# A change to a kernel

A Trainium2 kernel in raw Bass. Each change is traced through the code before it is run; then its result is given, and at the end why.

## The inputs

From the reference program:

~~~python
D_MODEL = 1024
BATCH = 1
SEQ = 512
DEPTH = 2
DEC_BATCH = 1
DEC_SEQ = 32
PAST_LEN = 128
CHUNK = 64
Q_BLOCK = 128
N_A_LAYERS = DEPTH // 2
N_B_LAYERS = DEPTH - N_A_LAYERS
SB_HEAD_DIM = 64
SB_HEADS = D_MODEL // SB_HEAD_DIM
SB_WIDTH = SB_HEADS * SB_HEAD_DIM
MLA_NOPE = 128
MLA_ROPE = 64
MLA_V = 128
MLA_QK = MLA_NOPE + MLA_ROPE
MLA_HEADS = D_MODEL // MLA_V
MLA_WIDTH = MLA_HEADS * MLA_V
KV_LORA = D_MODEL // 2
Q_LORA = D_MODEL // 2
ROPE_THETA = 10000.0
EPS = 1e-6
NEG_BIG = -1e30
kernel_name = "sb_mla_yoco_stream_step"
_drawn_inputs = setup_inputs
def setup_inputs(seed: int = 0) -> dict:
    key = jax.random.key(seed)
    ks = iter(jax.random.split(key, 32))
    def nrm(shape, scale=1.0):
        return jax.random.normal(next(ks), shape, jnp.float32) * scale
    def gain(shape):
        return 1.0 + 0.1 * nrm(shape)
    d = D_MODEL
    return {
        "x_prompt": nrm((BATCH, SEQ, d)),
        "x_sample": nrm((DEC_BATCH, DEC_SEQ, d)),
        "cache_sb_k": nrm((N_A_LAYERS, DEC_BATCH, PAST_LEN, SB_HEADS, SB_HEAD_DIM)),
        "cache_sb_v": nrm((N_A_LAYERS, DEC_BATCH, PAST_LEN, SB_HEADS, SB_HEAD_DIM)),
        "cache_mla_latent": nrm((DEC_BATCH, PAST_LEN, KV_LORA)),
        "cache_mla_kpe": nrm((DEC_BATCH, PAST_LEN, MLA_ROPE)),
        "g_pre_a": gain((N_A_LAYERS, d)),
        "w_in_a": nrm((N_A_LAYERS, d, 4 * SB_WIDTH), d ** -0.5),
        "g_q_a": gain((N_A_LAYERS, SB_HEAD_DIM)),
        "g_k_a": gain((N_A_LAYERS, SB_HEAD_DIM)),
        "w_o_a": nrm((N_A_LAYERS, SB_WIDTH, d), SB_WIDTH ** -0.5),
        "g_kv": gain((d,)),
        "w_kv_a": nrm((d, KV_LORA + MLA_ROPE), d ** -0.5),
        "g_kv_a": gain((KV_LORA,)),
        "g_kpe": gain((MLA_ROPE,)),
        "w_kv_b": nrm((KV_LORA, MLA_HEADS * (MLA_NOPE + MLA_V)), KV_LORA ** -0.5),
        "g_knope": gain((MLA_NOPE,)),
        "g_pre_b": gain((N_B_LAYERS, d)),
        "w_in_b": nrm((N_B_LAYERS, d, Q_LORA + MLA_WIDTH), d ** -0.5),
        "g_qa": gain((N_B_LAYERS, Q_LORA)),
        "w_q_b": nrm((N_B_LAYERS, Q_LORA, MLA_HEADS * MLA_QK), Q_LORA ** -0.5),
        "g_qn": gain((N_B_LAYERS, MLA_NOPE)),
        "g_qp": gain((N_B_LAYERS, MLA_ROPE)),
        "w_o_b": nrm((N_B_LAYERS, MLA_WIDTH, d), MLA_WIDTH ** -0.5),
        "g_final": gain((d,)),
    }
def setup_inputs(seed=0):
    import zlib
    import numpy as np
    out = dict(_drawn_inputs(seed))
    spreads = {}
    factors = {'g_q_a': 3.416, 'g_knope': 8.0, 'g_pre_b': 5.516, 'g_qa': 8.0, 'g_qn': 8.0, 'g_qp': 8.0}
    for name, (base, spread) in spreads.items():
        noise = np.random.default_rng([zlib.crc32(name.encode()), seed]).standard_normal(out[name].shape)
        drawn = base * np.exp(spread * noise) if base else spread * noise
        out[name] = __import__('jax').numpy.asarray(drawn.astype(out[name].dtype))
    for name, factor in factors.items():
        out[name] = (out[name] * factor).astype(out[name].dtype)
    return out
~~~

## The kernel

This version passes the check below. Parts that the changes do not touch are left out, as marked.

~~~python
from contextlib import ExitStack
import numpy as np
import concourse.bass as bass
from concourse import mybir
F32 = mybir.dt.float32
F32R = mybir.dt.float32r
BF16 = mybir.dt.bfloat16
ALU = mybir.AluOpType
ACT = mybir.ActivationFunctionType
AX = mybir.AxisListType
P = 128
D = 1024
KD = D // P
SEQ, SMP, PAST = 512, 32, 128
NT = SEQ // P
TT = NT + 1
TOK = SEQ + SMP
HALF = TOK // 2
HA = SEQ // 2
FLAT = KD * TOK + P - SMP
HD = 64
NP = D // P
# ... lines 23 to 27 left out
NOPE, ROPE, VD = 128, 64, 128
QK = NOPE + ROPE
QR = 2 * NOPE + 4 * ROPE
# ... lines 31 to 33 left out
KEYS = TOK + PAST
SKEY = SMP + PAST
# ... lines 36 to 39 left out
LB = KV + ROPE - LA
# ... lines 41 to 43 left out
for _g in range(G_D, G_OB):
    COLS[_g] = KL * WD
UA = 1 + 2 * NT
UNIT_A = [None] + [(h, i) for i in reversed(range(NT)) for h in range(2)]
OA = 1 + NT
CA = NT + 2
# ... lines 50 to 72 stand in the diff
ORDER = [NT] + list(range(NT))
UNIT_D = [None] + [(h, i) for h in range(2) for i in reversed(range(NT))]
CHUNKS = [("B", NT)] + [(w, t) for t in range(NT) for w in "QK"] + [("K", TT)]
CD = len(CHUNKS)
CHUNK_D = {s: n for n, s in enumerate(CHUNKS)}
TURN = {"B": "Z", "Q": "X", "K": "Y"}
# ... lines 79 to 83 left out
PE_D = [chunk(0), ("P", TT), chunk(1), ("S", 0), ("S", 1), turn(0), chunk(2), ("T", 0), ("S", 2),
        ("T", 1), turn(1), chunk(3), ("O", 0), ("S", 3), ("T", 2), turn(2), chunk(4), ("S", 4), ("T", 3),
        chunk(5), turn(3), ("T", 4), ("S", 5), ("O", 1), turn(4), chunk(6), ("S", 6), ("T", 5), turn(5), chunk(7), ("S", 7),
        ("T", 6), turn(6), ("S", 8), chunk(8), ("T", 7), ("T", 8), turn(7), chunk(9), turn(8), ("O", 2)]
ACT_D = [chunk(0), ("P", TT), chunk(1), ("S", 0), turn(0), ("S", 1), chunk(2), ("T", 0), ("V", 0), ("W", 0),
         ("S", 2), ("T", 1), turn(1), chunk(3), ("S", 3), ("T", 2), turn(2), ("W", 1), ("V", 1), chunk(4), ("S", 4),
         ("T", 3), chunk(5), turn(3), ("T", 4), ("W", 2), ("S", 5), ("V", 2), turn(4), chunk(6), ("T", 5), ("S", 6),
         turn(5), chunk(7), ("T", 6), ("S", 7), turn(6), ("S", 8), ("W", 3), ("V", 3), chunk(8), ("T", 7), ("T", 8),
         turn(7), chunk(9), turn(8)]
DVE_D = [chunk(0), ("N", 0), ("S", 0), chunk(1), ("R", 0), ("S", 1), ("N", 1), ("R", 1), chunk(2), ("S", 2), ("N", 2),
         ("W", 0), ("R", 2), chunk(3), ("O", 0), ("S", 3), ("N", 3), ("R", 3), chunk(4), ("S", 4), ("N", 4), ("R", 4),
         ("W", 1), chunk(5), ("S", 5), ("N", 5), ("R", 5), ("O", 1), ("W", 2), chunk(6), ("S", 6), ("N", 6), ("R", 6),
         chunk(7), ("S", 7), ("S", 8), ("N", 7), ("R", 7), ("R", 8), chunk(8), ("N", 8), ("W", 3), chunk(9), ("N", 9),
         ("O", 2)]
FILL_D = []
for _j in range(CD):
    FILL_D.append(chunk(_j))
    if _j:
        FILL_D.append(("N", _j - 1))
    if _j > 2:
        FILL_D.append(turn(_j - 3))
    if _j in (2, 4, 6, 8):
        FILL_D.append(("V", _j // 2 - 1))
    if _j in (5, 7, 8, 9):
        FILL_D.append(("W", (5, 7, 8, 9).index(_j)))
FILL_D += [("N", CD - 1), turn(CD - 3), turn(CD - 2)]
LAST_D = [("P", TT),
          ("S", 0), ("R", 0), ("H", 0), ("S", 1), ("R", 1), ("H", 1), ("T", 0), ("S", 2), ("R", 2),
          ("E", 0), ("H", 2), ("T", 1), ("O", 0), ("S", 3), ("R", 3), ("E", 1), ("H", 3), ("T", 2), ("U", 0),
          ("S", 4), ("R", 4), ("E", 2), ("F", 0), ("H", 4), ("T", 3), ("S", 5), ("R", 5), ("E", 3),
          ("F", 1), ("H", 5), ("T", 4), ("S", 6), ("R", 6), ("O", 1), ("E", 4), ("T", 5), ("S", 7),
          ("R", 7), ("E", 5), ("F", 2), ("T", 6), ("S", 8), ("R", 8), ("F", 3), ("T", 7), ("H", 6), ("F", 4),
          ("F", 5), ("T", 8), ("W", 0), ("E", 6), ("F", 6), ("O", 2)]
MX = sum(w == "X" for w, _ in PE_A[:PE_A.index(("M", 0))])
# ... lines 118 to 123 left out
AHEAD = {"C", "M", "G", "X", "Z", "Q", "K", "Y", "N", "B", "V"}
def order_d(p, step):
    return FILL_D if p < 0 else step if p + 1 < MP else LAST_D
def rope_tables():
    half = ROPE // 2
# ... lines 129 to 131 left out
    pos[SEQ:TOK] = PAST + np.arange(SMP)
# ... lines 133 to 135 left out
def build(nc, a, out, scratch):
# ... lines 137 to 152 left out
    with ExitStack() as ctx:
# ... lines 154 to 168 left out
        ident = keep("ident", [P, P])
# ... lines 170 to 172 left out
        g_qk = keep("g_qk", [P, 2, 2, HD])
# ... lines 174 to 176 left out
        g_kp = keep("g_kp", [P, ROPE])
# ... lines 178 to 180 left out
        cos_t = keep("cos_t", [P, TT, ROPE // 2])
        sin_t = keep("sin_t", [P, TT, ROPE])
        hs, o = alias("hs", [P, KD, SMP], o_rope)
        g_s, _ = alias("g_s", [P, 2, HD], o)
# ... lines 185 to 188 left out
        sq_pe = keep("sq_pe", [P, ROPE])
        o_pe = at[0]
        pe_tmp = keep("pe_tmp", [P, 3, ROPE])
        g_heads = alias("g_heads", [P, NOPE], o_pe + 4 * ROPE)[0]
        wts2 = alias("wts2", [P, 2, 2 * SMP], o_pe - 4 * ROPE)[0]
# ... lines 194 to 212 left out
        gt_f = alias("gt_f", [P, KD * TOK], o_gt)[0]
        x_in, _ = alias("x_in", [P, TT, D], o_gt)
# ... lines 215 to 218 left out
        smpn, o = alias("smpn", [P, 2, P], o)
# ... lines 220 to 224 left out
        vc, o = alias("vc", [P, 2, P], o)
        kct, o = alias("kct", [P, 2, SKEY], o)
        sgate, o = alias("sgate", [P, 2, TOK], o)
        dump_x, og = alias("dump_x", [P, D], o)
        g_rows, _ = alias("g_rows", [3 * KD, P], og)
        wt, o = alias("wt", [P, 2, NT, 2, P], o)
        wts, o = alias("wts", [P, 2, 2 * SMP], o)
# ... lines 232 to 237 left out
        seen_s, o = alias("seen_s", [P, SKEY], o, BF16)
# ... lines 239 to 241 left out
        x2, o = alias("x2", [P, TT, D], o_s)
        xn, o = alias("xn", [P, TT, D], o)
        dump, _ = alias("dump", [P, D], o)
# ... lines 245 to 248 left out
        kpet, o_d = alias("kpet", [P, SKEY], o)
# ... lines 250 to 254 left out
        g_lat, o = alias("g_lat", [P, KV], max(o, o_s + 8 * TT * D + 4 * D))
# ... lines 256 to 261 left out
        sg_flat, o = alias("sg", [P, NH * TOK], o)
# ... lines 263 to 265 left out
        q2n, o = alias("q2n", [P, 2, 2, TOK], o_ht)
        q2s, o = alias("q2s", [P, 2, SMP], o)
        k2t, o = alias("k2t", [P, 2, 2, KEYS], o)
        o_k2t = o
        wt2, o = alias("wt2", [P, NT, SEQ], o)
        pe_tmp2, o = alias("pe_tmp2", [P, 3, 2 * ROPE], o)
# ... lines 272 to 283 left out
        g_fin, _ = alias("g_fin", [P, D], o)
        x2e, o = alias("x2e", [P, NT, D], o_ht)
        assert o <= o_k2t
        dump2, o = alias("dump2", [P, D], o)
# ... lines 288 to 292 left out
        bank = [ctx.enter_context(nc.psum_tensor(f"bank{b}", [P, 512], F32)) for b in range(8)]
        XTB = [(bank[4], bank[5]), (bank[2], bank[3])]
        LAB, QAB = [bank[2], bank[0], bank[1]], [bank[1], bank[0]]
        PRJ, SCR, TRB, OUT, XB = bank[0:2], bank[2:4], bank[4:6], bank[6], bank[7]
        def sem(name):
            return ctx.enter_context(nc.semaphore(name))
# ... lines 299 to 303 left out
        s_x_in = [sem(f"s_x_in{i}") for i in range(TT)]
        s_rope_d = sem("s_rope_d")
        s_rows_d = sem("s_rows_d")
        s_const_d = sem("s_const_d")
        s_normed = sem("s_normed")
        s_kout = sem("s_kout")
# ... lines 310 to 315 stand in the diff
        s_x2sum = sem("s_x2sum")
        s_x2out = sem("s_x2out")
        s_ct = sem("s_ct")
        s_latc = sem("s_latc")
        s_latn = sem("s_latn")
        s_kper = sem("s_kper")
# ... lines 322 to 431 left out
        def acol(t, k, tile, width=TOK):
            return t[:, k * width + tile * P:k * width + tile * P + P]
        def row_tiles(g, j, slot, cols):
            m, n = gain_row(g)
            for K in range(j * KD // PIECES, (j + 1) * KD // PIECES):
                c = slice(K * n, (K + 1) * n)
                yield whi[slot][:, c], wlo[slot][:, c], raw[:, c], g_col[:, m, K:K + 1]
        def sample_gated(k):
            c = k * TOK + SEQ
            return gt_f[:, bass.ds(c, SMP)]
# ... lines 442 to 456 left out
        def _(sp):
# ... lines 458 to 504 left out
            def cache_pair(q, par):
                sp.dma_start(kc[:, par, :], ck[:, bass.ds(q * P, P)]).then_inc(s_kcd[par], 16)
                sp.dma_start(vc[:, par, :], cv[:, bass.ds(q * P, P)]).then_inc(s_vcd[par], 16)
# ... lines 508 to 520 left out
            for dst, src in [
# ... lines 522 to 527 left out
                    (g_s[0:SMP, 0, :], a["g_q_a"].to_broadcast([SMP, HD])),
                    (g_s[0:SMP, 1, :], a["g_q_a"].to_broadcast([SMP, HD])),
                    (g_s[SMP:2 * SMP, 0, :], a["g_k_a"].to_broadcast([SMP, HD])),
                    (g_s[SMP:2 * SMP, 1, :], a["g_k_a"].to_broadcast([SMP, HD])),
                    (g_kn[:, :], a["g_knope"].rearrange("(a n) -> a n", a=1).to_broadcast([P, NOPE])),
                    (g_kp[:, :], a["g_kpe"].rearrange("(a n) -> a n", a=1).to_broadcast([P, ROPE]))]:
# ... lines 534 to 537 left out
            def outputs(q, par):
# ... lines 539 to 544 left out
                sp.dma_start(ko_s[:, cols], smpn[SMP:2 * SMP, par, :]).then_inc(s_sout[par], 16)
                sp.dma_start(vo_s[:, cols], smpn[2 * SMP:3 * SMP, par, :]).then_inc(s_sout[par], 16)
            def step(p, par):
# ... lines 548 to 552 left out
                if not (isinstance(p, int) and (p + 2 >= NP or p < 0)):
                    sp.wait_ge(s_av, OA * p + 1)
# ... lines 555 to 589 left out
            for h in range(2):
                sp.dma_start(kpe[:, TT, h * ROPE:(h + 1) * ROPE], a["cache_mla_kpe"][0]).then_inc(s_latc, 16)
            load_late(G_QA)
            for i, t in enumerate(ORDER):
# ... lines 594 to 599 left out
                sp.dma_start(ko_[0, r0:r0 + n, :], kpe[0:n, t, 0:ROPE]).then_inc(s_latout, 16)
# ... lines 601 to 603 left out
            sp.dma_start(g_fin[:, :], a["g_final"].rearrange("(a n) -> a n", a=1).to_broadcast([P, D])).then_inc(s_gfin, 16)
            g_by_group = a["g_final"].rearrange("(a h j c) -> a h j c", a=1, h=2, j=4)
            for j in range(4):
                r = slice(j * SMP, (j + 1) * SMP)
# ... lines 608 to 618 left out
            for t in range(NT):
                for nh in range(2):
                    c = slice(nh * 512, (nh + 1) * 512)
# ... lines 622 to 625 left out
        def _(pe):
# ... lines 627 to 635 left out
            def sample_k(k):
                for j in range(4):
                    mm = pe.matmul(XB[j * SMP:(j + 1) * SMP, 0:P], hs[:, k, :],
                                   raw[:, k * 512 + j * P:k * 512 + (j + 1) * P], start=(k == 0), stop=(k == KD - 1),
                                   skip_group_check=True)
# ... lines 641 to 672 left out
            def gate_a(q, par, j):
# ... lines 674 to 678 left out
                mm = three(pe, b[:, 0:HA], [
                    ([whi[par][:, k * 512 + 384:k * 512 + 512], wlo[par][:, k * 512 + 384:k * 512 + 512]],
                     [ht[m][:, k * TOK + j * HA:k * TOK + (j + 1) * HA] for m in range(2)]) for k in range(KD)])
                mm.then_inc(s_proj, 1)
            def xpose_a(q, par, t):
                if t == NT:
                    pe.wait_ge(s_smp_n, q + 1)
                    pe.wait_ge(s_xev, XA * q + t)
                    pe.transpose(XB[:, 0:P], smpn[:, par, :], ident[:, :]).then_inc(s_xpose, 1)
# ... lines 688 to 695 left out
                for m in range(2):
                    mm = pe.transpose(XB[:, m * P:(m + 1) * P], qkn[:, t, m, :], ident[:, :])
                mm.then_inc(s_xpose, 1)
            def xpose_cache(q, par):
                pe.wait_ge(s_kcd[par], 8 * (q - par) + 16)
                pe.wait_ge(s_xev, XA * q + TT)
                pe.transpose(XB[:, 0:P], kc[:, par, :], ident[:, :]).then_inc(s_xpose, 1)
            def score_s(p, par):
# ... lines 704 to 706 left out
                pe.matmul(SCR[par][0:2 * SMP, 0:SKEY], qs[:, par, :], kct[:, par, :],
                          start=True, stop=True).then_inc(s_score, 1)
            def score_a(p, par, k):
                i = NT - 1 - k
                pe.wait_ge(s_stay, UA * p + 2 * k + 1)
                for h in range(2):
                    u = 1 + 2 * k + h
                    r = slice(h * HD, (h + 1) * HD)
                    pe.matmul(SCR[(par + u) % 2][:, 0:(i + 1) * P], qkt[r, par, 0, i * P:(i + 1) * P],
                              qkt[r, par, 1, 0:(i + 1) * P], start=True, stop=True).then_inc(s_score, 1)
            def turn_a(p, par, u):
# ... lines 718 to 722 left out
                for j, o in enumerate(offs):
                    mm = pe.transpose(TRB[ub][:, j * P:(j + 1) * P], wgt[:, ub, o:o + P], ident[:, :])
                mm.then_inc(s_tr, 1)
            def out_a(p, par, o):
                if begun(OA * p + o):
                    pe.wait_ge(s_odone, OA * p + o)
# ... lines 729 to 741 stand in the diff
                    pe.wait_ge(s_act_c, CA * p + NT)
                for j in range(i + 1):
                    for h in range(2):
# ... lines 745 to 750 stand in the diff
                st = [acol(gt[m], k, t) for m in range(2)]
                mv = [wcol(G_OA + nh, m, k, 0, 512, 512) for m in range(2)]
                b = bank[RES_BANK[n]][:, :]
                pe.matmul(b, st[0], mv[0], start=(k == 0), stop=False)
                pe.matmul(b, st[0], mv[1], start=False, stop=False)
# ... lines 756 to 763 left out
            def residual_sample(nh):
# ... lines 765 to 767 left out
                for k in range(KD):
                    if k % 2 == 0:
                        pe.wait_ge(s_raw[k // 2], raw_count(G_OA + nh))
                    for j in range(4):
                        mm = pe.matmul(bank[2][j * SMP:(j + 1) * SMP, nh * P:(nh + 1) * P], sample_gated(k),
                                       raw[:, k * 512 + j * P:k * 512 + (j + 1) * P], start=(k == 0), stop=(k == KD - 1),
                                       skip_group_check=True)
                mm.then_inc(s_res_smp, 1)
            def step_a(p, par, att=True, ahead=True):
                for what, n in START_A if not att else PE_A if ahead else PE_Z:
                    if what == "R":
# ... lines 779 to 781 left out
                    elif what in AHEAD:
                        q, qpar = p + 1, 1 - par
                        if what == "C":
                            proj_a(q, qpar, n)
                            if not att and n + 3 < NT:
                                turn_x(n + 3)
                        elif what == "M" and not (isinstance(q, int) and q + 1 >= NP):
                            sample_a(q + 1, q, MX)
                        elif what == "G":
                            gate_a(q, qpar, n)
                        elif what == "X":
# ... lines 793 to 795 left out
                    elif att:
                        if what == "S":
                            score_s(p, par)
                        elif what == "D":
                            score_a(p, par, n)
                        elif what == "T":
# ... lines 802 to 807 stand in the diff
                pe.wait_ge(s_xn, i + 1)
                for j in range(2):
                    if begun(2 * (i - 2) + j + 1):
                        pe.wait_ge(s_xt_lo, 2 * (i - 2) + j + 1)
                    for k in range(KD // 2):
                        K = j * KD // 2 + k
                        mm = pe.transpose(XTB[i % 2][j][:, k * P:k * P + n], x_in[0:n, t, K * P:(K + 1) * P],
                                          ident[0:n, 0:n])
# ... lines 816 to 818 left out
            pe.transpose(XB[:, 0:3 * KD], g_rows[:, :], ident[0:3 * KD, 0:3 * KD]).then_inc(s_gcol_t, 1)
# ... lines 820 to 825 left out
            step_a(-1, 1, att=False)
# ... lines 827 to 839 left out
            def turn_x2(i):
                t = ORDER[i]
                pe.wait_ge(s_xn, TT + i + 1)
                for j in range(2):
# ... lines 844 to 846 left out
                    if t == NT:
                        pe.transpose(b[:, 0:P], xn[:, NT, j * P:(j + 1) * P], ident[:, :]).then_inc(s_ct, 1)
                        continue
                    for k in range(KD // 2):
                        K = j * KD // 2 + k
                        mm = pe.transpose(b[:, k * P:(k + 1) * P], xn[:, t, K * P:(K + 1) * P], ident[:, :])
# ... lines 853 to 898 left out
            def lat_turn(i):
# ... lines 900 to 911 left out
                for k in range(KL):
                    pe.transpose(bank[4][:, k * P:(k + 1) * P], lat[:, t, k * P:(k + 1) * P], ident[:, :])
                pe.transpose(bank[5][:, 0:P], kpe[:, t, :], ident[:, :]).then_inc(s_latx, 1)
# ... lines 915 to 931 left out
            def qa_turn(t):
                pe.wait_ge(s_lat_lo, LT + t)
                pe.wait_ge(s_latn, TT + t + 1)
                for k in range(KL):
                    mm = pe.transpose(bank[4][:, k * P:(k + 1) * P], qan[:, k * P:(k + 1) * P], ident[:, :])
# ... lines 937 to 952 left out
            for m8 in range(NH):
# ... lines 954 to 956 left out
                for j in range(2):
                    n = 2 * m8 + j
                    pe.wait_ge(s_dve_c, CA * NP + n - 1)
                    three(pe, bank[2 + n % 2][:, 0:HALF], [
                        ([wcol(g, m, k, mm4 * P, P, 512) for m in range(2)],
                         [ht[m][:, k * TOK + j * HALF:k * TOK + (j + 1) * HALF] for m in range(2)])
# ... lines 963 to 975 left out
            def sample_d(q, par):
                b = chunk_bank(q, par, 0)
                chunk_free(q, 0)
                for k in range(KL):
                    pe.wait_ge(s_raw[k], raw_count(G_D + q))
                    w = raw[:, k * WD:(k + 1) * WD]
                    for j, c0 in enumerate((WQ, WQ + NOPE + VD, 0, QK)):
                        pe.matmul(b[j * SMP:(j + 1) * SMP, 0:P], smp_t[:, j // 2, k, :], w[:, c0:c0 + P],
                                  start=(k == 0), stop=(k == KL - 1), skip_group_check=True)
                for k in range(KL):
                    w = raw[:, k * WD:(k + 1) * WD]
                    ropes = w[:, 0:WQ].rearrange("p (h d) -> p h d", h=2)[:, :, NOPE:QK]
                    for j, (m, mv) in enumerate(((1, ropes), (0, w[:, WQ + NOPE:WQ + NOPE + VD]),
                                                 (0, w[:, WD - VD:WD]))):
                        mm = pe.matmul(b[j * SMP:(j + 1) * SMP, P:2 * P], smp_t[:, m, k, :], mv,
                                       start=(k == 0), stop=(k == KL - 1), skip_group_check=True)
# ... lines 992 to 1007 left out
            def turn_qk(q, what, t):
                c = CHUNK_D[{"Z": "B", "X": "Q", "Y": "K"}[what], t]
                if what == "Z":
# ... lines 1011 to 1014 left out
                    pe.transpose(XB[:, 0:P], qn2[:, 1, 0:P], ident[:, :])
                    pe.transpose(XB[:, P:P + SMP], qn2[0:SMP, 1, P:2 * P], ident[0:SMP, 0:SMP]).then_inc(s_xp2, 1)
                    return
                if what == "X":
# ... lines 1019 to 1024 left out
                src, n = (qn2, 4) if what == "X" else (kn2, 2)
                for m in range(n):
                    mm = pe.transpose(XB[:, m * P:(m + 1) * P], src[:, t % 2, m * P:(m + 1) * P], ident[:, :])
                mm.then_inc(s_xp2, 1)
            def score_d(p, par, u):
                ub = (par + u) % 2
                if begun(UA * p + u - 1):
                    pe.wait_ge(s_expd, UA * p + u - 1)
                if u == 0:
                    pe.wait_ge(s_xev2, CD * (p + 1))
# ... lines 1035 to 1045 stand in the diff
                pe.matmul(b[:, 0:(i + 1) * P], q2n[:, par, h, i * P:(i + 1) * P], k2t[:, par, h, 0:(i + 1) * P],
                          start=True, stop=False)
                for key in (krh, krl):
                    pe.matmul(b[:, 0:(i + 1) * P], qr[par][:, h, i * P:(i + 1) * P], key[:, 0:(i + 1) * P],
                              start=False, stop=key is krl)
                pe.matmul(b[:, i * P:(i + 1) * P], ident_b[:, :], chunk_mask[:, :], start=False, stop=True,
                          skip_group_check=True).then_inc(s_score2, 1)
            def turn_d(p, par, u):
# ... lines 1054 to 1058 left out
                for j, o in enumerate(offs):
                    mm = pe.transpose(TRB[ub][:, j * P:(j + 1) * P], prob[:, ub, o:o + P], ident[:, :])
                mm.then_inc(s_tr2, 1)
            def out_d(p, par, o):
# ... lines 1063 to 1065 left out
                if o == 0:
                    pe.wait_ge(s_act2, CD * (p + 1))
                    pe.wait_ge(s_dve2, CD * p + 1)
                    for h in range(2):
                        c = slice(h * SMP, (h + 1) * SMP)
                        pe.matmul(OUT[:, c], v2[0:SMP, par, h, NT, :], wts2[0:SMP, 0, c], start=True, stop=False)
                        mm = pe.matmul(OUT[:, c], v2[:, par, h, TT, :], wts2[:, 1, c], start=False, stop=True)
                    mm.then_inc(s_av2, 1)
                    return
                for j in range(NT):
                    mm = pe.matmul(OUT[:, j * P:SEQ], v2[:, par, o - 1, j, :], wt2[:, j, j * P:SEQ],
# ... lines 1077 to 1093 left out
            def last_sample(nh):
# ... lines 1095 to 1098 left out
                for k in range(KD):
                    for j in range(4):
                        mm = pe.matmul(XB[j * SMP:(j + 1) * SMP, nh * P:(nh + 1) * P], sg[:, k, SEQ:TOK],
                                       raw[:, k * 512 + j * P:k * 512 + (j + 1) * P], start=(k == 0), stop=(k == KD - 1),
                                       skip_group_check=True)
                mm.then_inc(s_ys_prod, 1)
            def step_d(p, par, att=True, ahead=True):
                for what, n in order_d(p, PE_D):
# ... lines 1107 to 1117 left out
                    elif att:
# ... lines 1119 to 1124 left out
                        elif what == "S":
                            score_d(p, par, n)
                        elif what == "T":
                            turn_d(p, par, n)
                        elif what == "O":
                            out_d(p, par, n)
            step_d(-1, 1, att=False)
# ... lines 1132 to 1173 left out
        def gt_pair(t, p):
            return t[:, bass.ds(p * TOK, SEQ)]
        def turned(t, tile, n, k=KL, width=LS * P):
            return t[:, 0:k * width].rearrange("p (k c) -> p k c", k=k)[:, :, tile * P:tile * P + n]
        def half_turned(t, j, tile, n):
            return t[:, j * KD // 2 * TOK:(j + 1) * KD // 2 * TOK].rearrange(
# ... lines 1180 to 1187 left out
        def _(act):
            def split_piece(g, j, slot, cols):
# ... lines 1190 to 1196 left out
                c = slice(j * n, (j + 1) * n)
# ... lines 1198 to 1234 left out
            def chunk_a(q, par, c):
# ... lines 1236 to 1243 left out
                if c == 0:
                    if begun(OA * (q - 1)):
                        act.wait_ge(s_av, OA * (q - 1))
# ... lines 1247 to 1255 left out
            def sample_a(g, par):
# ... lines 1257 to 1259 left out
                if begun(OA * (g - 2) + 1):
                    act.wait_ge(s_av, OA * (g - 2) + 1)
# ... lines 1262 to 1265 left out
                nc.scalar.activation(smpn[2 * SMP:P, par, :], XB[2 * SMP:P, 0:P], ACT.Copy).then_inc(s_smp_e, 1)
            def xev_a(q, par, t):
                act.wait_ge(s_xpose, XA * q + t + 1)
                if t == NT:
# ... lines 1270 to 1276 left out
                    nc.scalar.activation(sgate[:, par, SEQ:TOK], XB[:, 3 * SMP:P], ACT.Copy).then_inc(s_xev, 1)
# ... lines 1278 to 1291 left out
            def wtev_a(p, par, u):
                ub = (par + u) % 2
                act.wait_ge(s_tr, UA * p + u + 1)
                if u == 0:
                    if begun(OA * (p - 1) + 1):
                        act.wait_ge(s_av, OA * (p - 1) + 1)
# ... lines 1298 to 1302 left out
                if h == 0:
                    used = OA * p + NT - i - 1 - (1 if i >= 2 else 0)
                    if begun(used):
                        act.wait_ge(s_av, used)
# ... lines 1307 to 1485 left out
            def xev_d(q, par, what, t):
                c = CHUNK_D[{"Z": "B", "X": "Q", "Y": "K"}[what], t]
                act.wait_ge(s_xp2, CD * q + c + 1)
                if what == "Z":
# ... lines 1490 to 1492 left out
                    nc.scalar.activation(q2s[:, par, :], XB[:, P:P + SMP], ACT.Copy).then_inc(s_xev2, 1)
# ... lines 1494 to 1590 left out
        def _(pool):
# ... lines 1592 to 1613 left out
            nc.gpsimd.memset(ident[:, :], 0.0).then_inc(s_pad, 1)
# ... lines 1615 to 1617 left out
            nc.gpsimd.memset(ht[0][:, KD * TOK:FLAT].bitcast(F32), 0.0).then_inc(s_pad, 1)
            nc.gpsimd.memset(ht[1][:, KD * TOK:FLAT].bitcast(F32), 0.0).then_inc(s_pad, 1)
            nc.gpsimd.memset(wgt[:, :, :], 0.0).then_inc(s_pad, 1)
            nc.gpsimd.memset(qs[:, :, :], 0.0).then_inc(s_pad, 1)
            nc.gpsimd.memset(smpn[:, :, :], 0.0).then_inc(s_pad, 1)
# ... lines 1623 to 1627 left out
            nc.gpsimd.tensor_copy(ident_b[:, :], ident[:, :]).then_inc(s_masks, 1)
# ... lines 1629 to 1641 left out
            nc.gpsimd.memset(chunk_mask[0:HD, HD:P], BIG).then_inc(s_masks, 1)
# ... lines 1643 to 1680 left out
            def rms_lat(n):
# ... lines 1682 to 1689 left out
                if n < TT:
                    nc.gpsimd.tensor_scalar(lat_ms[:, n, 1:2], lat_ss[:, n, 1:2], 1.0 / ROPE, EPS,
# ... lines 1692 to 1706 left out
            nc.gpsimd.memset(prob[:, 0, 0:SKEY], 0.0).then_inc(s_zeros_d, 1)
# ... lines 1708 to 1718 left out
            def step_d(p, par, ahead=True):
                for what, n in order_d(p, DVE_D):
                    if what in "BQK" and ahead:
                        rms_d(p + 1, 1 - par, what, n)
                    elif what == "N" and ahead and CHUNKS[n][0] == "Q":
# ... lines 1724 to 1727 left out
            def first_half(t):
                pool.wait_ge(s_half_ss, t + 1)
                nc.gpsimd.tensor_scalar(half_ms[:, t:t + 1], row_ss[:, 1, t:t + 1], 1.0 / D, EPS, ALU.mult,
                                        ALU.add).then_inc(s_half_ms, 1)
            def second_half(t):
                pool.wait_ge(s_half_ss, NT + t + 1)
                pool.wait_ge(s_half_ms, NT + t)
                nc.gpsimd.tensor_scalar(row_ms[:, 2, t:t + 1], row_ss[:, 2, t:t + 1], 1.0 / D, half_ms[:, t:t + 1],
# ... lines 1736 to 1747 left out
        def _(dve):
# ... lines 1749 to 1754 left out
            def x_lo(t):
                n = P if t < NT else SMP
                i = XSEQ.index(t)
                for j in range(2):
                    if t == NT:
                        ks = slice(j * KD // 2, (j + 1) * KD // 2)
# ... lines 1761 to 1768 left out
            def split_piece(g, j, slot, cols):
                n = cols // PIECES
                c = slice(j * n, (j + 1) * n)
# ... lines 1772 to 1800 left out
            v.tensor_scalar(g_qk[:, 0, :, :], g_qk[:, 0, :, :], HD ** -0.5, None, ALU.mult).then_inc(s_gscale, 1)
            v.tensor_scalar(g_q[:, :], g_q[:, :], QK ** -0.5, None, ALU.mult).then_inc(s_gscale, 1)
            v.tensor_scalar(g_s[0:SMP, :, :], g_s[0:SMP, :, :], HD ** -0.5, None, ALU.mult).then_inc(s_gscale, 1)
# ... lines 1804 to 1808 left out
            def sums_a(q, par, c):
# ... lines 1810 to 1813 left out
                v.tensor_reduce(ssq[:, sl, :], sq[:, :].rearrange("p (a d) -> p a d", a=4), AX.X,
                                ALU.add).then_inc(s_msq_d, 1)
                dve.wait_ge(s_msq_d, NT * q + c + 1)
                v.tensor_scalar(msq[:, sl, :], ssq[:, sl, :], 1.0 / HD, EPS, ALU.mult, ALU.add).then_inc(s_mean, 1)
            def scale_a(q, par, c):
# ... lines 1819 to 1828 left out
                v.tensor_tensor(both.rearrange("p (a d) -> p a d", a=4),
                                b[:, 0:2 * P].rearrange("p (a d) -> p a d", a=4),
                                rstd[:, sl, :].unsqueeze(2).to_broadcast([P, 4, HD]), ALU.mult).then_inc(s_dve_c, 1)
# ... lines 1832 to 1834 left out
            def gate_a(q, par, j):
                c = NT + j
                dve.wait_ge(s_act_c, CA * q + c + 1)
                v.tensor_tensor(sgate[:, par, j * HA:(j + 1) * HA], PRJ[c % 2][:, 0:HA], sigm[:, 0:HA],
                                ALU.mult).then_inc(s_dve_c, 1)
            def gate_sample(q, par):
                dve.wait_ge(s_xev, XA * q + TT)
                v.tensor_tensor(sgate[:, par, SEQ:TOK], sgate[:, par, SEQ:TOK], sigm_s[:, :], ALU.mult).then_inc(s_sgs, 1)
            def sample_sums(g):
                r = slice(0, 2 * SMP)
                dve.wait_ge(s_smp_e, g + 1)
                v.tensor_reduce(ssq_s[r, :], sq_s[r, :].rearrange("p (h d) -> p h d", h=2), AX.X,
                                ALU.add).then_inc(s_smp_ss, 1)
                dve.wait_ge(s_smp_ss, g + 1)
                v.tensor_scalar(msq_s[r, :], ssq_s[r, :], 1.0 / HD, EPS, ALU.mult, ALU.add).then_inc(s_smp_ms, 1)
            def sample_norm(g, par):
                r = slice(0, 2 * SMP)
# ... lines 1852 to 1856 left out
                for h in range(2):
                    last = v.scalar_tensor_tensor(out=smpn[r, par, h * HD:(h + 1) * HD], in0=smpr[r, h * HD:(h + 1) * HD],
                                                  scalar=rstd_s[r, h:h + 1], in1=g_s[r, h, :], op0=ALU.mult, op1=ALU.mult)
                last.then_inc(s_smp_n, 1)
            def weight_a(p, par, u):
                ub = (par + u) % 2
                dve.wait_ge(s_stay, UA * p + u + 1)
                r, n = (2 * SMP, SKEY) if u == 0 else (P, (UNIT_A[u][1] + 1) * P)
                back = stay[0:r, ub, SEQ - n:SEQ][:, ::-1]
                mask = seen_s[0:r, :] if u == 0 else seen[:, SEQ - n:SEQ]
                v.tensor_tensor_scan(out=left[0:r, ub, SEQ - n:SEQ][:, ::-1], data0=back, data1=mask[:, ::-1],
                                     initial=1.0, op0=ALU.mult, op1=ALU.max).then_inc(s_left, 1)
                dve.wait_ge(s_left, UA * p + u + 1)
                if begun(UA * p + u - 1):
# ... lines 1871 to 1876 stand in the diff
                    if begun(p):
                        dve.wait_ge(s_ghi, p)
                    if begun(p):
# ... lines 1880 to 1886 stand in the diff
                v.tensor_tensor(gated[:, c], OUT[:, c], sgate[:, par, c], ALU.mult).then_inc(s_odone, 1)
            def step_a(p, par, att=True, ahead=True):
                for what, n in START_A if not att else DVE_A if ahead else DVE_Z:
                    if what == "C" and ahead:
                        if not att and n + 3 < NT:
                            x_lo(n + 3)
                        if not att and n == 0:
                            sample_sums(0)
                        sums_a(p + 1, 1 - par, n)
                    elif what == "N" and ahead:
                        scale_a(p + 1, 1 - par, n)
                        if not att and n == 0:
                            sample_norm(0, 0)
                    elif what == "M" and ahead and not (isinstance(p, int) and p + 2 >= NP):
                        sample_sums(p + 2)
                    elif what == "V" and ahead and not (isinstance(p, int) and p + 2 >= NP):
                        sample_norm(p + 2, par)
                    elif what == "G" and ahead:
                        gate_a(p + 1, 1 - par, n)
                    elif what == "E" and ahead:
                        gate_sample(p + 1, 1 - par)
                    elif what == "W":
# ... lines 1909 to 1912 left out
                    elif what == "H" and att:
                        out_lo(p)
                    elif what == "S" and att:
                        weight_a(p, par, 0)
                    elif what == "D" and att:
                        weight_a(p, par, 1 + 2 * n)
# ... lines 1919 to 1924 stand in the diff
            with dve.Fori(0, 2) as i:
                step_a(2 * i + 1, 1)
                step_a(2 * i + 2, 0)
            step_a(5, 1)
            step_a(6, 0)
            step_a(7, 1, ahead=False)
            def add_x(t, nh):
                c = slice(nh * 512, (nh + 1) * 512)
# ... lines 1933 to 1952 left out
            for t in range(NT):
                add_x(t, 1)
                if t == 0:
                    dve.wait_ge(s_x2fold, 1)
                    v.tensor_scalar(smp_ms[:, :], bank[2][:, 2 * P:2 * P + 1], 1.0 / D, EPS, ALU.mult,
# ... lines 1958 to 1968 left out
            def rotate(dst, t, n):
                dve.wait_ge(s_rope, 3 * n + 1)
                v.tensor_tensor(pe_tmp[:, 1, :].rearrange("p (h d) -> p h d", h=2),
                                pe_tmp[:, 0, :].rearrange("p (h d) -> p h d", h=2),
                                cos_t[:, t, :].unsqueeze(1).to_broadcast([P, 2, ROPE // 2]),
# ... lines 1974 to 1978 left out
                return v.tensor_tensor(dst.rearrange("p (h d) -> p h d", h=2),
                                       pe_tmp[:, 1, :].unsqueeze(1).to_broadcast([P, 2, ROPE]),
                                       pe_tmp[:, 2, :].unsqueeze(1).to_broadcast([P, 2, ROPE]), ALU.add)
            def lat_lo(i):
# ... lines 1983 to 1991 left out
                if t < NT:
                    c = slice(t * P, (t + 1) * P)
# ... lines 1994 to 2057 left out
            def sums_d(q, par, what, t):
# ... lines 2059 to 2062 left out
                if what == "B":
                    dve.wait_ge(s_act2, CD * q + c + 1)
                    v.tensor_scalar(msq[0:SMP, sl, 2:4], ssq[0:SMP, sl, 2:4], 1.0 / ROPE, EPS, ALU.mult,
# ... lines 2066 to 2069 left out
                if what == "Q":
                    dve.wait_ge(s_act2, CD * q + c + 1)
                    by_head = sqd[:, 0:WQ].rearrange("p (h d) -> p h d", h=2)
                    v.tensor_reduce(ssq[:, sl, 0:2], by_head[:, :, 0:NOPE], AX.X, ALU.add)
                    v.tensor_reduce(ssq[:, sl, 2:4], by_head[:, :, NOPE:QK], AX.X, ALU.add).then_inc(s_sum2, 1)
                    dve.wait_ge(s_sum2, CD * q + c + 1)
                    v.tensor_scalar(msq[:, sl, 2:4], ssq[:, sl, 2:4], 1.0 / ROPE, EPS, ALU.mult, ALU.add)
                else:
                    dve.wait_ge(s_sqk, SK * q + min(t, NT) + 1)
                    v.tensor_reduce(ssq[:, sl, 0:2], sqd[:, 0:2 * NOPE].rearrange("p (h d) -> p h d", h=2), AX.X,
# ... lines 2080 to 2083 left out
            def sample_norm_d(q, par, sl, b):
                r = slice(0, SMP)
# ... lines 2086 to 2088 left out
                for h in range(2):
                    last = v.scalar_tensor_tensor(out=pe_tmp2[r, 0, h * ROPE:(h + 1) * ROPE],
                                                  in0=b[r, P + h * ROPE:P + (h + 1) * ROPE],
# ... lines 2092 to 2100 left out
                v.tensor_tensor(pe_tmp2[r, 1, :].rearrange("p (h d) -> p h d", h=4),
                                pe_tmp2[r, 0, :].rearrange("p (h d) -> p h d", h=4),
                                cos_t[r, NT, :].unsqueeze(1).to_broadcast([SMP, 4, ROPE // 2]),
                                ALU.mult).then_inc(s_rope2, 1)
                swapped = pe_tmp2[r, 0, :].rearrange("p (h s d) -> p h s d", h=2, s=2)[:, :, ::-1, :]
                v.tensor_tensor(pe_tmp2[r, 2, :].rearrange("p (h s d) -> p h s d", h=2, s=2), swapped,
                                sin_t[r, NT, :].rearrange("p (s d) -> p s d", s=2).unsqueeze(1)
                                .to_broadcast([SMP, 2, 2, ROPE // 2]), ALU.mult).then_inc(s_rope2, 1)
                dve.wait_ge(s_rope2, n3 + 3)
                v.tensor_tensor(qn2[r, 1, P:2 * P], pe_tmp2[r, 1, :], pe_tmp2[r, 2, :], ALU.add).then_inc(s_nrm2, 1)
            def norm_d(q, par, what, t):
# ... lines 2112 to 2153 left out
                v.tensor_tensor(pe_tmp2[:, 2, :].rearrange("p (h s d) -> p h s d", h=2, s=2), swapped,
                                sin_t[:, t, :].rearrange("p (s d) -> p s d", s=2).unsqueeze(1)
                                .to_broadcast([P, 2, 2, ROPE // 2]), ALU.mult).then_inc(s_rope2, 1)
# ... lines 2157 to 2173 left out
            def gate_out_d(p, o):
# ... lines 2175 to 2181 left out
                v.tensor_tensor(head, OUT[:, 0:SEQ], head, ALU.mult).then_inc(s_od2, 1)
# ... lines 2183 to 2240 left out
            v.tensor_scalar(smp_ms[:, :], XB[:, 2 * P:2 * P + 1], 1.0 / D, EPS, ALU.mult, ALU.add).then_inc(s_ys_ms, 1)
# ... lines 2242 to 2268 left out
~~~

## The check

Each version is built for the chip and then run in the instruction-level simulator with its race detector on. The run must end, and the outputs must be finite and agree with the reference within bounds. A version can fail by a data race, a semaphore race, a deadlock, NaN or inf, wrong values, a read of memory that it has not written, or a refusal by the build. The simulator fills memory that was never written with NaN and refuses most reads of bytes that still belong to an earlier tile.

## Change 1, to the kernel above

~~~diff
--- before.py
+++ after.py
@@ -50,23 +50,23 @@
 XA = TT + 1
 XSEQ = [NT] + list(range(NT))
 PE_A = [("C", 0), ("S", 0), ("C", 1), ("D", 0), ("X", 0), ("C", 2), ("X", 1), ("T", 0), ("D", 1), ("T", 1), ("O", 0),
-        ("C", 3), ("T", 2), ("M", 0), ("D", 2), ("O", 1), ("T", 3), ("X", 2), ("T", 4), ("D", 3), ("X", 3), ("G", 0),
+        ("C", 3), ("F", 0), ("T", 2), ("M", 0), ("D", 2), ("O", 1), ("T", 3), ("X", 2), ("T", 4), ("D", 3), ("X", 3), ("G", 0),
         ("X", 4), ("T", 5), ("T", 6), ("O", 2), ("Z", 0), ("T", 7), ("T", 8), ("O", 3), ("G", 1), ("O", 4)]
 ACT_A = [("W", 0), ("C", 0), ("W", 1), ("S", 0), ("C", 1), ("X", 0), ("W", 2), ("D", 0), ("T", 0), ("X", 1), ("C", 2),
          ("D", 1), ("T", 1), ("T", 2), ("C", 3), ("M", 0), ("D", 2), ("X", 2), ("T", 3), ("X", 3), ("D", 3), ("T", 4),
          ("G", 0), ("X", 4), ("T", 5), ("T", 6), ("T", 7), ("T", 8), ("W", 3), ("G", 1), ("Z", 0), ("H", 0)]
-DVE_A = [("C", 0), ("N", 0), ("C", 1), ("S", 0), ("N", 1), ("D", 0), ("O", 0), ("C", 2), ("W", 0), ("D", 1), ("C", 3),
-         ("N", 2), ("M", 0), ("N", 3), ("O", 1), ("D", 2), ("D", 3), ("O", 2), ("G", 0), ("O", 3), ("E", 0), ("W", 1), ("V", 0),
+DVE_A = [("C", 0), ("N", 0), ("C", 1), ("S", 0), ("N", 1), ("D", 0), ("F", 0), ("C", 2), ("W", 0), ("D", 1), ("C", 3),
+         ("O", 0), ("N", 2), ("M", 0), ("N", 3), ("O", 1), ("D", 2), ("D", 3), ("O", 2), ("G", 0), ("O", 3), ("E", 0), ("W", 1), ("V", 0),
          ("W", 2), ("W", 3), ("G", 1), ("O", 4), ("H", 0)]
 START_A = [("C", 0), ("N", 0), ("C", 1), ("N", 1), ("W", 0), ("X", 0), ("C", 2), ("N", 2), ("W", 1), ("X", 1), ("C", 3),
            ("N", 3), ("W", 2), ("M", 0), ("X", 2), ("G", 0), ("X", 3), ("W", 3), ("V", 0), ("X", 4), ("G", 1), ("Z", 0), ("E", 0)]
-PE_Z = [("S", 0), ("D", 0), ("R", 0), ("D", 1), ("T", 0), ("R", 1), ("T", 1), ("O", 0), ("R", 2), ("T", 2), ("D", 2),
+PE_Z = [("S", 0), ("D", 0), ("R", 0), ("D", 1), ("T", 0), ("R", 1), ("T", 1), ("O", 0), ("R", 2), ("F", 0), ("T", 2), ("D", 2),
         ("R", 3), ("O", 1), ("T", 3), ("R", 4), ("T", 4), ("D", 3), ("R", 5), ("O", 2), ("T", 5), ("R", 6), ("T", 6),
         ("R", 7), ("O", 3), ("R", 8), ("T", 7), ("R", 9), ("T", 8), ("R", 10), ("O", 4)]
 PE_Z += [("J", 0)] + [("R", r) for r in range(11, 3 * (KD - 1))]
 ACT_Z = [("S", 0), ("D", 0), ("T", 0), ("D", 1), ("T", 1), ("T", 2), ("D", 2), ("T", 3), ("T", 4), ("D", 3), ("T", 5),
          ("T", 6), ("T", 7), ("T", 8), ("H", 0), ("W", 0), ("W", 1)]
-DVE_Z = [("S", 0), ("D", 0), ("D", 1), ("O", 0), ("D", 2), ("O", 1), ("D", 3), ("O", 2), ("O", 3), ("O", 4), ("H", 0),
+DVE_Z = [("S", 0), ("D", 0), ("D", 1), ("F", 0), ("O", 0), ("D", 2), ("O", 1), ("D", 3), ("O", 2), ("O", 3), ("O", 4), ("H", 0),
          ("W", 0), ("W", 1)]
 RES_BANK = [0, 1, 7, 3, 0, 1, 3, 1]
 RES_FREE = {NT: 1, NT + 1: 2, NT + 2: 4, NT + 3: 6}
@@ -310,6 +310,8 @@
         s_act_c = sem("s_act_c")
         s_vout = [sem(f"s_vout{i}") for i in range(2)]
         s_av = sem("s_av")
+        s_av_parts = sem("s_av_parts")
+        s_av_copy = sem("s_av_copy")
         s_glo = sem("s_glo")
         s_x2d = [sem(f"s_x2d{i}") for i in range(TT)]
         s_rows_g = sem("s_rows_g")
@@ -729,13 +731,14 @@
                 pe.wait_ge(s_wtev, UA * p + 2 * o + 1)
                 if o == 0:
                     pe.wait_ge(s_vcd[par], 8 * (p - par) + 16)
+                    own = slice(2 * SMP, 3 * SMP)
                     for h in range(2):
-                        r = slice(h * HD, (h + 1) * HD)
-                        c = slice(h * SMP, (h + 1) * SMP)
-                        pe.matmul(OUT[r, 0:SMP], vc[:, par, r], wts[:, 0, c], start=True, stop=False)
-                        mm = pe.matmul(OUT[r, 0:SMP], smpn[2 * SMP:3 * SMP, par, r], wts[2 * SMP:3 * SMP, 1, c],
-                                       start=False, stop=True)
-                    mm.then_inc(s_av, 1)
+                        r, c = slice(h * HD, (h + 1) * HD), slice(h * SMP, (h + 1) * SMP)
+                        pe.matmul(OUT[2 * h * SMP:(2 * h + 1) * SMP, 0:HD], wts[:, 0, c], vc[:, par, r],
+                                  start=True, stop=True, skip_group_check=True)
+                        mm = pe.matmul(OUT[(2 * h + 1) * SMP:(2 * h + 2) * SMP, 0:HD], wts[own, 1, c], smpn[own, par, r],
+                                       start=True, stop=True, skip_group_check=True)
+                    mm.then_inc(s_av_parts, 1)
                     return
                 i = NT - o
                 if o == 1:
@@ -745,6 +748,14 @@
                         r = slice(h * HD, (h + 1) * HD)
                         mm = pe.matmul(OUT[r, i * P:(i + 1) * P], vtok[:, par, j, r], wt[:, i % 2, j, h, :],
                                        start=(j == 0), stop=(j == i))
+                mm.then_inc(s_av, 1)
+            def fold_a(p, par):
+                pe.wait_ge(s_av_copy, p + 1)
+                for j in range(2):
+                    for h in range(2):
+                        r = slice(h * HD, (h + 1) * HD)
+                        mm = pe.matmul(OUT[r, HD:HD + SMP], wts[r, 0, :], ident[r, (2 * h + j) * SMP:(2 * h + j + 1) * SMP],
+                                       start=(j == 0), stop=(j == 1), skip_group_check=True)
                 mm.then_inc(s_av, 1)
             def residual_k(n, k):
                 t, nh = n % NT, n // NT
@@ -802,6 +813,8 @@
                             turn_a(p, par, n)
                         elif what == "O":
                             out_a(p, par, n)
+                        elif what == "F":
+                            fold_a(p, par)
             def turn_x(t):
                 n = P if t < NT else SMP
                 i = XSEQ.index(t)
@@ -1035,11 +1048,12 @@
                 b = SCR[ub]
                 if u == 0:
                     for h in range(2):
-                        r, o = slice(h * ROPE, (h + 1) * ROPE), slice(h * SMP, (h + 1) * SMP)
-                        pe.matmul(b[o, 0:SKEY], q2n[:, par, h, SEQ:TOK], k2t[:, par, h, SEQ:KEYS],
-                                  start=True, stop=False)
-                        mm = pe.matmul(b[o, 0:SKEY], q2s[r, par, :], kpet[r, :],
-                                       start=False, stop=True)
+                        pe.matmul(b[h * SMP:(h + 1) * SMP, 0:SKEY], q2n[:, par, h, SEQ:TOK], k2t[:, par, h, SEQ:KEYS],
+                                  start=True, stop=False, skip_group_check=True)
+                    for h in range(2):
+                        r = slice(h * ROPE, (h + 1) * ROPE)
+                        mm = pe.matmul(b[h * SMP:(h + 1) * SMP, 0:SKEY], q2s[r, par, :], kpet[r, :],
+                                       start=False, stop=True, skip_group_check=True)
                     mm.then_inc(s_score2, 1)
                     return
                 h, i = UNIT_D[u]
@@ -1871,6 +1885,9 @@
                     dve.wait_ge(s_tr, UA * p + u - 1)
                 v.tensor_tensor(wgt[0:r, ub, 0:n], left[0:r, ub, SEQ - n + 1:SEQ + 1], left[0:r, ub, SEQ - n:SEQ],
                                 ALU.subtract).then_inc(s_wgt, 1)
+            def parts_a(p):
+                dve.wait_ge(s_av_parts, p + 1)
+                v.tensor_scalar(wts[:, 0, :], OUT[:, 0:HD], 1.0, None, ALU.mult).then_inc(s_av_copy, 1)
             def gate_out(p, par, o):
                 dve.wait_ge(s_av, OA * p + o + 1)
                 if o == 0:
@@ -1880,7 +1897,7 @@
                         dve.wait_ge(s_glo, p)
                 if o == 0:
                     dve.wait_ge(s_sgs, p + 1)
-                    v.tensor_tensor(sample_gated(p), OUT[:, 0:SMP], sgate[:, par, SEQ:TOK],
+                    v.tensor_tensor(sample_gated(p), OUT[:, HD:HD + SMP], sgate[:, par, SEQ:TOK],
                                     ALU.mult).then_inc(s_odone, 1)
                     return
                 c = slice((NT - o) * P, (NT - o + 1) * P)
@@ -1919,6 +1936,8 @@
                         weight_a(p, par, 2 + 2 * n)
                     elif what == "O" and att:
                         gate_out(p, par, n)
+                    elif what == "F" and att:
+                        parts_a(p)
             step_a(-1, 1, att=False)
             dve.wait_ge(s_masks, 6)
             step_a(0, 0)
~~~

### Trace

**Step 1. Hunks in order.**
- Schedules: PE_A gains ("F", 0) after ("C", 3), and PE_Z gains it after ("R", 2). DVE_A puts F where O 0 stood and moves O 0 behind C 3. DVE_Z puts F between ("D", 1) and ("O", 0).
- Semaphores: two new ones, `s_av_parts` and `s_av_copy`.
- `out_a`, o == 0: four matmuls into OUT (bank 6) quadrants 0 to 3, columns 0:64, then `s_av_parts` +1. `s_av` is no longer incremented there.
- New `fold_a`: waits `s_av_copy`, reads `wts` and `ident`, writes OUT columns 64:96, increments `s_av`.
- PE `step_a`: dispatches F.
- `score_d`, u == 0: the loops are split and `skip_group_check` is added.
- New `parts_a` on DVE: OUT[:, 0:64] to wts[:, 0, :].
- `gate_out`, o == 0: reads OUT columns 64:96.
- DVE `step_a`: dispatches F.

**Step 2. Arithmetic and operand shapes of the parts.** For h = 0, `wts[:, 0, c]` is [128, 32] and `vc[:, par, r]` is [128, 64], so the output is [32, 64] at partitions 0:32. The own part has K = 32 at partitions 64:96 and lands at 32:64. For h = 1 the outputs sit at 64:96 and 96:128. All starts are multiples of 32, and each output has a quadrant to itself. The Trainium skill says a first matmul clears written bits over its bank and the quadrants it writes, so these four cannot disturb each other. The smpn and wts rows 64:96 are the same bytes the removed code read.

**Step 3. Does the fold rebuild the old result?** `wts[r, 0, :]` is K = 64, M = 64, and `ident[r, (2h+j)*32 : +32]` is K = 64, N = 32. For h = 1, j = 1 the identity picks partition 96 + s, the own part of head 1. For h = 0, j = 0 it picks partition s. Output [d, s] is therefore cache part plus own part. With j outer and h inner, h = 0 starts on quadrants 0 and 1 and h = 1 on quadrants 2 and 3; neither start clears the other's bits before j = 1 adds. Correct.

**Step 4. Can the write to wts or the bank sharing race?** DVE overwrites wts[:, 0, :] after `dve.wait_ge(s_av_parts, p + 1)`, so after the PE reads. The next ACT writer waits `act.wait_ge(s_av, OA * (p - 1) + 1)`, which the earlier step's fold supplies. Fold starts after `s_av_copy`, so after the DVE read of OUT. Out 1 writes OUT only after `s_odone` reaches OA*p + 1, which is gate 0. `s_av` still counts fold as number 1, provided F precedes O 1 on PE, and it does in both lists. For p = 0 the counts are s_av_parts 1, s_av_copy 1, s_av 1; for p = 7 they are 8, 8, 36. No race shows.

**Step 5. Does PE_A with DVE_A progress?** Relevant PE order: T 0, D 1, T 1, O 0, C 3, F 0, T 2, ..., O 1. Relevant DVE order: D 0, F 0, C 2, W 0, D 1, C 3, O 0. DVE F 0 needs PE O 0, which needs ACT T 0 (`s_wtev` at UA*p + 1) and the units 0 and 1 already weighted by DVE S 0 and D 0. PE F 0 then gets `s_av_copy`, and T 2 follows, using unit 2, also from D 0. DVE D 1 runs units 3 and 4. Unit 4 executes `dve.wait_ge(s_tr, UA * p + u - 1)`, that is UA*p + 3, which T 2 supplies. Since DVE F 0 stands before D 1, nothing circles. DVE C 3 needs ACT's chunk 3, which stands behind ACT T 2, again reachable. DVE O 0 then releases PE O 1. The waits inside `proj_a` are left out; N 1 precedes F on DVE, so the bank that C 3 reuses has been scaled. This pairing is sound on the printed lines.

**Step 6. Does PE_Z with DVE_Z progress?** These are used once, by `step_a(7, 1, ahead=False)`. PE order: S 0, D 0, R 0, D 1, T 0, R 1, T 1, O 0, R 2, F 0, T 2. DVE order: S 0, D 0, D 1, F 0, O 0. The order of D 1 and F is the reverse of DVE_A's. Question: can DVE get through D 1 before PE F 0?

With UA = 9 and p = 7, UA*p = 63. DVE entry ("D", 1) calls `weight_a(p, par, 1 + 2 * n)` with u = 3 and then `weight_a(p, par, 2 + 2 * n)` with u = 4.
- u = 3 waits s_tr >= 63 + 2 = 65. T 0 and T 1 raise it from 63 to 65, and both stand before F on PE. It passes.
- u = 4 waits s_tr >= 63 + 3 = 66. The wait protects wgt slot ub, shared by units 2 and 4, and the 66th increment is `mm.then_inc(s_tr, 1)` of T 2.

PE T 2 stands after F 0. PE F 0 executes `pe.wait_ge(s_av_copy, p + 1)`, that is 8, while steps 0 to 6 have left 7. The eighth comes from DVE `parts_a(7)`, the entry after D 1. So DVE waits for T 2, T 2 sits behind F 0 on the PE queue, and F 0 waits for DVE. The guard `begun` concerns the first counts only; 66 is well past the beginning. The old PE_Z had no wait on a DVE result between O 0 and T 2 that stands behind D 1 on DVE, so the cycle is new.

**Step 7. Can anything else break the cycle?** Of the printed lines, only `turn_a` increments `s_tr`, and only `parts_a` increments `s_av_copy`. The PE instruction stream passes its waits in order; the Trainium skill allows only weight loads to be pulled ahead, never a later turn past a blocked wait. The cycle holds on every schedule.

**Step 8. Remaining places.** In `score_d` the two heads occupy quadrants 0 and 1 separately, so starting both before either second matmul clears nothing that is needed. `q2s[r]` with r at 64:128 keeps its earlier operand form. `parts_a` has one PSUM input and an SBUF destination, legal on VectorE. The full count of semaphores is left out, so two more cannot be set against the 256 on the core, of which some are reserved.

**Step 9. Weighing.** Data flow, values and the seven PE_A steps look right. The last attention step is forecast to stop: PE at F 0 for s_av_copy >= 8, DVE in unit 4 for s_tr >= 66. It is certain and nothing earlier is found, so a deadlock is the forecast.

Verdict before the run: it deadlocks (chance of passing: 3 in 100).

### Result

The version deadlocked.

~~~text
DeadlockException: Deadlock detected!
simulate(): machine quiescent with 25 timeline(s) still parked — deadlock:
  Core 0: PE waits for DVE, DVE waits for PE.
  The program has branches, so an instruction said to be still to come may never run.
  Core 0: PE is stuck at I-2868 (Matmult, kernel.py:757): s_av_copy (Sem125) is 7 and must be >= 8. DVE I-8974 (TensorScalarPtr, kernel.py:1890) would add 1, but comes 1 instruction after I-8972, where DVE is stuck.
  Core 0: DVE is stuck at I-8972 (TensorTensor, kernel.py:1886): s_tr (Sem163) is 65 and must be >= 66. PE I-2877 (Matmult, kerne
~~~

## Trying a fix

Step 6 found this cycle: PE I-2868 is F 0 (s_av_copy 7, needs 8), and DVE I-8972 is unit 4 (s_tr 65, needs 66); PE's supplying line is cut. DVE_Z must run F before D 1, as DVE_A does; PE_Z can stay.

~~~diff
--- before.py
+++ after.py
@@ -67,5 +67,5 @@
 ACT_Z = [("S", 0), ("D", 0), ("T", 0), ("D", 1), ("T", 1), ("T", 2), ("D", 2), ("T", 3), ("T", 4), ("D", 3), ("T", 5),
          ("T", 6), ("T", 7), ("T", 8), ("H", 0), ("W", 0), ("W", 1)]
-DVE_Z = [("S", 0), ("D", 0), ("D", 1), ("F", 0), ("O", 0), ("D", 2), ("O", 1), ("D", 3), ("O", 2), ("O", 3), ("O", 4), ("H", 0),
+DVE_Z = [("S", 0), ("D", 0), ("F", 0), ("D", 1), ("O", 0), ("D", 2), ("O", 1), ("D", 3), ("O", 2), ("O", 3), ("O", 4), ("H", 0),
          ("W", 0), ("W", 1)]
 RES_BANK = [0, 1, 7, 3, 0, 1, 3, 1]
~~~

DVE F 0 then needs only PE O 0, whose turns use units 0 and 1, weighed by S 0 and D 0. It raises s_av_copy to 8, PE passes F 0 and T 2 raises s_tr to 66 for unit 4. No count or space changes. The left-out residual waits and the second layer's reordered score_d, not yet reached by the run, are the remaining risks; both look small. Chance of passing: 90 in 100.

The patched version passed the check.

The run confirms that moving one entry of `DVE_Z` cures the cycle and that the new `score_d` order passes the check; the patched version was not run on a chip. Every part of the change stays. In the last attention step DVE now weighs units 3 and 4 only after it has copied the parts. "must run F before D 1" is too strong: by the counts, moving F 0 behind T 2 in `PE_Z` would also do.

## Why change 1 failed

The rule, from code and message: each queue's waits block what stands behind them. Here both queues had the entry that the other needed behind a wait on it. As step 7 says, only weight loads are pulled ahead on TensorE, so a chip would hang too, though that was not run. Before the change, DVE's first read of OUT followed `s_av` from O 0, and PE waited for that gate only at O 1, behind T 2.

The trace in hindsight. Step 6 decided it, and step 7 rightly found no printed line that breaks the cycle.

Step 6's "no wait on a DVE result between O 0 and T 2" rests on partly omitted lines of `residual_k` and the R dispatch. Step 5 leaned on unseen waits in `proj_a`; the stop at p = 7 shows that the seven PE_A steps were got through, which settles that pairing in the simulator. No second fault was named, and the patched version showed none. Step 4 did not ask about different row tiles writing one PSUM bank at once, which the skill's PSUM page warns of; no run shows its effect on a chip.

To carry over. When a change adds a round trip between two engines, place both entries in every schedule variant that does this work, the final one without look-ahead included, and check with real counts that the work before the producer's entry needs nothing queued behind the consumer's wait.
